# A change to a kernel

A Trainium2 kernel in Tile. Each change is traced through the code before it is run; then its result is given, and at the end why.

## The inputs

From the reference program:

~~~python
D_MODEL = 1024
BATCH = 1
SEQ = 256
DEPTH = 2
D_CONV = D_MODEL
CONV_GROUPS = 8
SHORT_CONV_K = 3
D_RNN = D_MODEL
RNN_HEADS = 4
RNN_HEAD_DIM = D_RNN // RNN_HEADS
RNN_CONV_K = 4
LRU_C = 8.0
N_BRANCH = 2
D_FF = 2816
D_IN = 3 * D_CONV + 2 * D_RNN + N_BRANCH * D_MODEL
SPLITS = (D_CONV, 2 * D_CONV, 3 * D_CONV, 3 * D_CONV + D_RNN, 3 * D_CONV + 2 * D_RNN)
ALPHA = (2.0 * DEPTH) ** 0.25
BETA = (8.0 * DEPTH) ** -0.25
LN_EPS = 1e-5
kernel_name = "hybrid_shortconv_rglru_macaron_deepnorm"
_drawn_inputs = setup_inputs
def setup_inputs(seed: int = 0) -> dict:
    key = jax.random.key(seed)
    ks = jax.random.split(key, 20)
    f32 = jnp.float32
    nrm = lambda k, shape, scale: jax.random.normal(k, shape, f32) * scale
    x = jax.random.normal(ks[0], (BATCH, SEQ, D_MODEL), f32)
    w_in = nrm(ks[1], (DEPTH, D_MODEL, D_IN), D_MODEL ** -0.5)
    b_merge = nrm(ks[2], (DEPTH, N_BRANCH * D_MODEL), 0.1)
    sc_w = nrm(ks[3], (DEPTH, SHORT_CONV_K, D_CONV), SHORT_CONV_K ** -0.5)
    rc_w = nrm(ks[4], (DEPTH, RNN_CONV_K, D_RNN), RNN_CONV_K ** -0.5)
    rc_b = nrm(ks[5], (DEPTH, D_RNN), 0.02)
    rg_w = nrm(ks[6], (DEPTH, 2, RNN_HEADS, RNN_HEAD_DIM, RNN_HEAD_DIM), RNN_HEAD_DIM ** -0.5)
    rg_b = nrm(ks[7], (DEPTH, 2, D_RNN), 0.1)
    u = jax.random.uniform(ks[8], (DEPTH, D_RNN), f32, 0.9, 0.999)
    s_a = u ** (1.0 / LRU_C)
    a_param = jnp.log(s_a) - jnp.log1p(-s_a)
    w_out_conv = nrm(ks[9], (DEPTH, D_CONV, D_MODEL), D_CONV ** -0.5)
    w_out_rnn = nrm(ks[10], (DEPTH, D_RNN, D_MODEL), D_RNN ** -0.5)
    w_o = nrm(ks[11], (DEPTH, D_MODEL, D_MODEL), BETA * D_MODEL ** -0.5)
    ffn_w1 = nrm(ks[12], (DEPTH, 2, D_MODEL, 2 * D_FF), D_MODEL ** -0.5)
    ffn_w2 = nrm(ks[13], (DEPTH, 2, D_FF, D_MODEL), BETA * D_FF ** -0.5)
    ln_g = 1.0 + nrm(ks[14], (DEPTH, 3, D_MODEL), 0.02)
    ln_b = nrm(ks[15], (DEPTH, 3, D_MODEL), 0.02)
    return {"x": x, "w_in": w_in, "b_merge": b_merge, "sc_w": sc_w, "rc_w": rc_w,
            "rc_b": rc_b, "rg_w": rg_w, "rg_b": rg_b, "a_param": a_param,
            "w_out_conv": w_out_conv, "w_out_rnn": w_out_rnn, "w_o": w_o,
            "ffn_w1": ffn_w1, "ffn_w2": ffn_w2, "ln_g": ln_g, "ln_b": ln_b}
def setup_inputs(seed=0):
    import zlib
    import numpy as np
    out = dict(_drawn_inputs(seed))
    spreads = {}
    factors = {'b_merge': 5.035, 'rc_b': 3.927, 'rg_b': 8.0}
    for name, (base, spread) in spreads.items():
        noise = np.random.default_rng([zlib.crc32(name.encode()), seed]).standard_normal(out[name].shape)
        drawn = base * np.exp(spread * noise) if base else spread * noise
        out[name] = __import__('jax').numpy.asarray(drawn.astype(out[name].dtype))
    for name, factor in factors.items():
        out[name] = (out[name] * factor).astype(out[name].dtype)
    return out
~~~

## The kernel

This version passes the check below.

~~~python
import math
from contextlib import ExitStack, nullcontext
import concourse.bass as bass
import concourse.tile as tile
from concourse import mybir
from concourse.masks import make_identity
from concourse._compat import with_exitstack
F32 = mybir.dt.float32
F32R = mybir.dt.float32r
AF = mybir.ActivationFunctionType
ALU = mybir.AluOpType
P = 128
NBUF = 6
NRAW = 4
NSLOT = 14
LAG = 3
LOOK = 6
WARM = 8
NFILL = 2
AHEAD = 400
MIX = [
    (t.rstrip("0123"), int(t[-1]) if t[-1].isdigit() else 0)
    for t in (
        "c0 x0 v0 x1 x2 x3 rg0 c1 rg1 b0 v1 rg2 b1 rg3 sqrt c2 v2 b2 c3 v3 b3 lru0 gb0 lru1 "
        "wc0 wc1 wc2 lru2 wc3 ga0 ga1 lru3 ga2 ga3 y0 y1 y2 y3 gb1 gb2 gb3 wr0 wr1 wr2 wr3"
    ).split()
]
class Unit:
    def __init__(self, srcs, shape):
        self.srcs, self.shape = srcs, shape
@with_exitstack
def trunk_kernel(
    ctx: ExitStack,
    tc: tile.TileContext,
    x: bass.AP,
    w_in: bass.AP,
    b_merge: bass.AP,
    sc_w: bass.AP,
    rc_w: bass.AP,
    rc_b: bass.AP,
    rg_w: bass.AP,
    rg_b: bass.AP,
    a_param: bass.AP,
    w_out_conv: bass.AP,
    w_out_rnn: bass.AP,
    w_o: bass.AP,
    ffn_w1: bass.AP,
    ffn_w2: bass.AP,
    ln_g: bass.AP,
    ln_b: bass.AP,
    out: bass.AP,
):
    nc = tc.nc
    _, S, D = x.shape
    DEPTH = w_in.shape[0]
    DFF = ffn_w2.shape[2]
    NT = S // P
    KD = D // P
    KF = DFF // P
    NPF = KF // 2
    ALPHA = (2.0 * DEPTH) ** 0.25
    EPS = 1e-5
    GC = math.sqrt(2.0 / math.pi)
    NPAIR = KD // 2
    const = ctx.enter_context(tc.tile_pool(name="const", bufs=1))
    praw = ctx.enter_context(tc.tile_pool(name="praw", bufs=NRAW))
    phi = ctx.enter_context(tc.tile_pool(name="phi", bufs=NBUF))
    plo = ctx.enter_context(tc.tile_pool(name="plo", bufs=NBUF))
    act = ctx.enter_context(tc.tile_pool(name="act", bufs=NSLOT))
    small = ctx.enter_context(tc.tile_pool(name="small", bufs=4))
    pw = ctx.enter_context(tc.tile_pool(name="pw", bufs=8, space=bass.MemoryType.PSUM))
    def slot(name, dt=F32):
        return act.tile([P, 2, S], dt, tag="s", name=name)
    def bank(name):
        return pw.tile([P, 512], F32, tag="w", name=name)
    def f(ap):
        return ap.bitcast(F32)
    ident = const.tile([P, P], F32, name="ident")
    xtok = const.tile([P, NT, D], F32, name="xtok")
    xh = const.tile([P, KD, S], F32R, name="xh")
    xl = const.tile([P, KD, S], F32R, name="xl")
    yh = const.tile([P, KD * S + 128], F32R, name="yh")
    yl = const.tile([P, KD * S + 128], F32R, name="yl")
    gB = const.tile([P, D], F32, name="gB")
    bB = const.tile([P, D], F32, name="bB")
    NV = 13 * KD
    O_BM, O_SC, O_RC, O_RB, O_RG, O_A = 0, 2 * KD, 5 * KD, 9 * KD, 10 * KD, 12 * KD
    vec = const.tile([P, DEPTH, NV], F32, name="vec")
    hbm = const.tile([P, DEPTH, 2 * KD], F32, name="hbm")
    hrg = const.tile([P, DEPTH, 2 * KD], F32, name="hrg")
    sp2 = const.tile([P, DEPTH, KD], F32, name="sp2")
    tiny = const.tile([P, 1], F32, name="tiny")
    mhalf = const.tile([P, 1], F32, name="mhalf")
    def load_x(hh):
        for t in range(NT):
            cols = slice(hh * 512, (hh + 1) * 512)
            nc.sync.dma_start(out=xtok[:, t, cols], in_=x[0, t * P : (t + 1) * P, cols])
    rows = []
    def load_vectors():
        r = slot("rows")[:NV, :, :P]
        for src, o, n in (
            (b_merge, O_BM, 2 * KD),
            (sc_w.rearrange("l k d -> l (k d)"), O_SC, 3 * KD),
            (rc_w.rearrange("l k d -> l (k d)"), O_RC, 4 * KD),
            (rc_b, O_RB, KD),
            (rg_b.rearrange("l k d -> l (k d)"), O_RG, 2 * KD),
            (a_param, O_A, KD),
        ):
            nc.sync.dma_start(out=r[o : o + n], in_=src.rearrange("l (r p) -> r l p", p=P))
        rows.extend(r[:, l, :] for l in range(DEPTH))
    def vectors_pe():
        ps = bank("vps")
        for l in range(DEPTH):
            nc.tensor.transpose(ps[:, l * NV : (l + 1) * NV], rows[l], ident[:NV, :NV])
        nc.scalar.copy(vec.rearrange("p l v -> p (l v)"), ps[:, : DEPTH * NV])
    def vectors_post():
        nc.vector.tensor_scalar_mul(hbm, vec[:, :, O_BM : O_BM + 2 * KD], 0.5)
        nc.vector.tensor_scalar_mul(hrg, vec[:, :, O_RG : O_RG + 2 * KD], 0.5)
        a = vec[:, :, O_A : O_A + KD]
        shp = [P, DEPTH, KD]
        t = {n: const.tile(shp, F32, name=f"sp_{n}") for n in ("na", "e", "base", "d", "q", "acc")}
        nc.vector.scalar_tensor_tensor(t["na"], a, -1.0, a, op0=ALU.mult, op1=ALU.min)
        nc.gpsimd.memset(t["base"], math.e)
        nc.gpsimd.tensor_tensor(t["e"], t["base"], t["na"], op=ALU.pow)
        nc.vector.tensor_scalar_add(t["d"], t["e"], 2.0)
        nc.vector.reciprocal(t["d"], t["d"])
        nc.vector.tensor_mul(t["d"], t["d"], t["e"])
        nc.vector.tensor_mul(t["q"], t["d"], t["d"])
        nc.vector.tensor_scalar_mul(t["acc"], t["q"], 1.0 / 19)
        for n in (17, 15, 13, 11, 9, 7, 5, 3):
            nc.vector.scalar_tensor_tensor(
                t["acc"], t["acc"], 1.0 / n, t["q"], op0=ALU.add, op1=ALU.mult
            )
        nc.vector.scalar_tensor_tensor(t["acc"], t["acc"], 1.0, t["d"], op0=ALU.add, op1=ALU.mult)
        nc.vector.tensor_scalar(t["na"], a, -1.0, 0.0, op0=ALU.mult, op1=ALU.max)
        nc.vector.scalar_tensor_tensor(
            t["na"], t["acc"], 2.0, t["na"], op0=ALU.mult, op1=ALU.add
        )
        nc.vector.tensor_scalar_mul(sp2, t["na"], 2.0)
    units = []
    last_mm = [None]
    gate = [None, 0]
    def unit(srcs, shape):
        units.append(Unit(srcs, shape))
        return units[-1]
    def unit_a(w, c0):
        return unit([(0, w[:, c0 : c0 + 256].rearrange("(k p) c -> p k c", p=P))], (KD, 256))
    def unit_b(w, q):
        return unit([(0, w[q * 256 : (q + 1) * 256, :].rearrange("(k p) c -> p k c", p=P))], (2, D))
    def unit_half(parts, h):
        n = 512 // len(parts)
        srcs = []
        for i, (w, c0) in enumerate(parts):
            s = w[h * 512 : (h + 1) * 512, c0 : c0 + n].rearrange("(k p) c -> p k c", p=P)
            srcs.append((i * n, s))
        return unit(srcs, (4, 512))
    def load_unit(u, parts=1):
        u.raw = praw.tile([P, 2048], F32, tag="raw", name="raw")
        u.hi = phi.tile([P, 2048], F32R, tag="hi", name="hi")
        u.lo = plo.tile([P, 2048], F32R, tag="lo", name="lo")
        view = lambda t: t.rearrange("p (a b) -> p a b", b=u.shape[-1])
        u.h, u.l = view(u.hi), view(u.lo)
        n = u.shape[0] // parts
        for i in range(parts):
            ks = slice(i * n, (i + 1) * n)
            for c0, src in u.srcs:
                u.load = nc.sync.dma_start(out=view(u.raw)[:, ks, c0 : c0 + src.shape[-1]], in_=src[:, ks])
    def high(u, i=0, parts=1, copy=None):
        part = slice(i * 2048 // parts, (i + 1) * 2048 // parts)
        (copy or nc.scalar.copy)(u.hi[:, part], u.raw[:, part])
    def low(u, i=0, parts=1):
        part = slice(i * 2048 // parts, (i + 1) * 2048 // parts)
        with tc.issue_after(gate[0]) if gate[1] else nullcontext():
            nc.vector.tensor_sub(u.lo[:, part], u.raw[:, part], f(u.hi[:, part]))
        gate[1] = max(gate[1] - 1, 0)
    def emit_unit(u):
        load_unit(u)
        high(u)
        low(u)
    def mm(ps, lhs, rhs, first, last):
        last_mm[0] = nc.tensor.matmul(ps, lhs, rhs, start=first, stop=last).ins
        return last_mm[0]
    def mm_cols(ps, u, c, xs, first=True, last=True):
        for k, ah, al in xs:
            mm(ps, u.h[:, k, c : c + P], ah, first and k == xs[0][0], False)
        for k, ah, al in xs:
            mm(ps, u.h[:, k, c : c + P], al, False, False)
        for k, ah, al in xs:
            mm(ps, u.l[:, k, c : c + P], ah, False, last and k == xs[-1][0])
    def row(t, k, n, shift=0):
        return t[:, shift + k * S : shift + (k + n) * S]
    def split(name, v, j=NPAIR, shift=0):
        if j < NPAIR:
            h, lo = (row(t, 2 * j, 2, shift).rearrange("p (a b) -> p a b", b=S) for t in (yh, yl))
        else:
            h, lo = slot(name + "h", F32R), slot(name + "l", F32R)
        nc.scalar.copy(h, v)
        nc.vector.tensor_sub(lo, v, f(h))
        return h, lo
    steps = []
    def step(pe=None, post=None, free=0, need=()):
        steps.append((pe, post, free, need))
    def x_pairs():
        return [(k, xh[:, k, :], xl[:, k, :]) for k in range(KD)]
    def warm_up(n):
        ps = bank("warm")
        for i in range(n):
            nc.tensor.matmul(ps, warm[:, :P], warm, start=True, stop=True)
    def turn(t, hh):
        ps = bank("xT")
        for i in range(4):
            c = 4 * hh + i
            nc.tensor.transpose(ps[:, i * P : (i + 1) * P], xtok[:, t, c * P : (c + 1) * P], ident)
        v = ps.rearrange("p (k s) -> p k s", s=P)
        dh = xh[:, 4 * hh : 4 * hh + 4, t * P : (t + 1) * P]
        dl = xl[:, 4 * hh : 4 * hh + 4, t * P : (t + 1) * P]
        nc.scalar.copy(dh, v)
        return dl, v, dh
    def rest(dl, v, dh):
        return nc.vector.tensor_sub(dl, v, f(dh))
    def transpose_x(t, hh):
        return rest(*turn(t, hh))
    def load_gb(l, n, behind):
        with tc.issue_after(behind.load.ins):
            nc.sync.dma_start(out=gB, in_=ln_g[l, n : n + 1, :].broadcast_to([P, D]))
            nc.sync.dma_start(out=bB, in_=ln_b[l, n : n + 1, :].broadcast_to([P, D]))
    def layer_norm(t, acc, c, last):
        st = small.tile([P, len(acc), 6], F32, tag="st", name="st")
        mv = small.tile([P, 2], F32, tag="mv", name="mv")
        rs = small.tile([P, 1], F32, tag="rs", name="rs")
        z = xtok[:, t, :]
        for i, (c0, n, ps) in enumerate(acc):
            zc = z[:, c0 : c0 + n]
            nc.vector.scalar_tensor_tensor(zc, ps, c, zc, op0=ALU.mult, op1=ALU.add)
            nc.vector.bn_stats(st[:, i, :], zc)
        nc.vector.bn_aggr(mv, st)
        nc.vector.tensor_scalar_add(rs, mv[:, 1:2], EPS)
        nc.gpsimd.tensor_tensor(rs, rs, mhalf, op=ALU.pow)
        for hh in range(2):
            s_ = slice(hh * 512, (hh + 1) * 512)
            nc.vector.scalar_tensor_tensor(z[:, s_], z[:, s_], mv[:, 0:1], gB[:, s_], op0=ALU.subtract, op1=ALU.mult)
            nc.vector.scalar_tensor_tensor(z[:, s_], z[:, s_], rs, bB[:, s_], op0=ALU.mult, op1=ALU.add)
            if last:
                nc.sync.dma_start(out=out[0, t * P : (t + 1) * P, s_], in_=z[:, s_])
            elif t == 0:
                transpose_x(t, hh)
    def form_b(us, stat, c, l, n, last):
        Q = len(us)
        cuts = [[(0, 512), (512, 512)] for _ in range(NT)]
        if last:
            cuts[NT - 1] = [(0, 512), (512, 256), (768, 256)]
        acc = {}
        def pe(q, t, i):
            c0, n_ = cuts[t][i]
            if q == 0:
                acc[t, i] = bank("acc")[:, :n_]
            for kk in range(2):
                sh, sl = stat(q, kk, t)
                wh, wl = us[q].h[:, kk, c0 : c0 + n_], us[q].l[:, kk, c0 : c0 + n_]
                mm(acc[t, i], sh, wh, q == 0 and kk == 0, False)
                mm(acc[t, i], sl, wh, False, False)
                mm(acc[t, i], sh, wl, False, q == Q - 1 and kk == 1)
        for q in range(Q - LAG):
            step(lambda q=q: [pe(q, t, i) for t in range(NT) for i in range(len(cuts[t]))],
                 (lambda: load_gb(l, n, us[0])) if q == 0 else None, 1, [us[q]])
        for t in range(NT):
            for i in range(len(cuts[t])):
                for q in range(Q - LAG, Q):
                    free = int(last and t == NT - 1 and i == len(cuts[t]) - 1)
                    step(lambda q=q, t=t, i=i: pe(q, t, i), None, free, [us[q]])
            def norm(t=t):
                with tc.high_priority(offset=AHEAD):
                    layer_norm(t, [(*cuts[t][i], acc[t, i]) for i in range(len(cuts[t]))], c, last)
            step(None, norm)
    def filler(us, post, tokens_first):
        ps, behind = {}, [None]
        nb = len(us) // 2
        def pe(t, b, h, lo_=0, hi_=3):
            if h == 0 and lo_ == 0:
                ps[t, b] = bank("fill")
            u, p_, o = us[2 * b + h], ps[t, b], t * P
            ks = [4 * h + kk for kk in range(4)]
            for n, (x_, w_) in list(enumerate(((xh, u.h), (xl, u.h), (xh, u.l))))[lo_:hi_]:
                for kk, k in enumerate(ks):
                    ins = mm(p_, x_[:, k, o : o + P], w_[:, kk, :], n == 0 and k == 0, n == 2 and k == KD - 1)
            behind[0] = ins
        def turn_second():
            with tc.high_priority(offset=AHEAD), tc.issue_after(behind[0]):
                transpose_x(1, 0)
                gate[:] = [transpose_x(1, 1).ins, LAG]
        def opening():
            for t in range(NT):
                ps[t, 0] = bank("fill")
            def go(h, i, act, w, last=False):
                for t in range(NT):
                    for kk in (2 * i, 2 * i + 1):
                        k = 4 * h + kk
                        first = act is xh and w is us[0].h and k == 0
                        mm(ps[t, 0], act[:, k, t * P : (t + 1) * P], w[:, kk, :], first, last and k == KD - 1)
            with tc.manual_schedule(engines={nc.tensor.engine, nc.scalar.engine, nc.vector.engine}):
                warm_up(WARM)
                xs = [turn(t, 0) for t in range(NT)]
                warm_up(WARM // 2 - 1)
                rest(*xs[0])
                for h in range(2):
                    u = us[h]
                    for i in range(2):
                        high(u, i, 2, nc.vector.tensor_copy if h + i == 0 else None)
                        go(h, i, xh, u.h)
                        if h + i == 0:
                            rest(*xs[1])
                        if (h, i) == (0, 1):
                            xs = [turn(t, 1) for t in range(NT)]
                        if h == 1 and i == 0:
                            for x_ in xs:
                                rest(*x_)
                        low(u, i, 2)
                        go(h, i, xl, u.h)
                        go(h, i, xh, u.l, last=True)
        order = [(t, b, h) for t in range(NT) for b in range(nb) for h in range(2)]
        if not tokens_first:
            step(opening, lambda: [post(t, 0, ps[t, 0]) for t in range(NT)], 2, us[:2])
            order = [(t, b, h) for b in range(1, nb) for h in range(2) for t in range(NT)]
        for i, (t, b, h) in enumerate(order):
            if tokens_first and i == len(order) // 2 - 1:
                step(lambda t=t, b=b, h=h: pe(t, b, h, 0, 2))
                step(turn_second, None, LAG)
                step(lambda t=t, b=b, h=h: pe(t, b, h, 2, 3), lambda t=t, b=b: post(t, b, ps[t, b]), 0, [us[2 * b + h]])
                continue
            step(lambda t=t, b=b, h=h: pe(t, b, h), (lambda t=t, b=b: post(t, b, ps[t, b])) if h == 1 else None,
                 int(t == 1), [us[2 * b + h]])
        step(None, lambda: nc.scalar.mul(xtok, xtok, ALPHA))
    def ffn(l, i, n, last):
        w1, w2 = ffn_w1[l, i], ffn_w2[l, i]
        hs = {}
        opens = (l, i) == (0, 0)
        nfill = NFILL if opens else 1
        fill = [unit_half([(w1, 256 * b), (w1, DFF + 256 * b)], h) for b in range(nfill) for h in range(2)]
        ga, up = {}, {}
        for j in range(nfill, NPF):
            ga[j] = unit_a(w1, 256 * j)
            up[j] = unit_a(w1, DFF + 256 * j)
        us = [unit_b(w2, q) for q in range(NPF)]
        def swish(g, u, shape, name):
            v = slot(name)
            o = v.rearrange("p a b -> p (a b)")[:, : shape]
            nc.scalar.activation(o, g, AF.Tanh, scale=0.5)
            nc.vector.scalar_tensor_tensor(o, o, 1.0, g, op0=ALU.add, op1=ALU.mult)
            nc.vector.tensor_mul(o, o, u)
            return v
        tok = {}
        def post_fill(t, b, ps):
            tok[t, b] = swish(ps[:, 0:256], ps[:, 256:512], 256, "hf")
        filler(fill, post_fill, not opens)
        def fill_transposes(b):
            ps = bank("hT")
            h, lo = slot("h0h", F32R), slot("h0l", F32R)
            for t in range(NT):
                v = tok[t, b].rearrange("p a b -> p (a b)")
                for c in range(2):
                    with tc.issue_after(last_mm[0]):
                        nc.tensor.transpose(
                            ps[:, c * S + t * P : c * S + (t + 1) * P], v[:, c * P : (c + 1) * P], ident
                        )
            p3 = ps.rearrange("p (c s) -> p c s", s=S)
            nc.scalar.copy(h, p3)
            nc.vector.tensor_sub(lo, p3, f(h))
            hs[b] = h, lo
        banks = {}
        def pe(j, which, u):
            b = bank("gu")
            banks[j, which] = b
            for c in range(2):
                mm_cols(b[:, c * S : (c + 1) * S], u, c * P, x_pairs())
        def post(j):
            v = swish(banks[j, 0], banks[j, 1], 512, "hv")
            hs[j] = split("h", v, j - 5 if 5 <= j < 9 else NPAIR, 16)
        for j in range(nfill, NPF):
            step(lambda j=j: pe(j, 0, ga[j]), None, 1, [ga[j]])
            if 1 <= j - nfill <= nfill:
                step(lambda b=j - nfill - 1: fill_transposes(b))
            step(lambda j=j: pe(j, 1, up[j]), lambda j=j: post(j), 1, [up[j]])
        form_b(us, lambda q, kk, t: [v[:, kk, t * P : (t + 1) * P] for v in hs[q]], 0.25, l, n, last)
    def mixer(l, n):
        w = w_in[l]
        fill = [unit_half([(w, 3 * D)], h) for h in range(2)]
        cols = {"c": (w, D), "v": (w, 2 * D), "b": (w, 0), "x": (w, 3 * D), "y": (w, 4 * D), "ga": (w, 5 * D), "gb": (w, 6 * D),
                "wc": (w_out_conv[l], 0), "wr": (w_out_rnn[l], 0)}
        U = {}
        for key, j in MIX:
            if key in cols and (key, j) not in (("x", 0), ("x", 1)):
                U[key, j] = unit_a(cols[key][0], cols[key][1] + 256 * j)
            elif (key, j) == ("rg", 0):
                for g in range(2):
                    U["rg", g] = unit(
                        [(0, rg_w[l, g].rearrange("h (i p) j -> p (h i) j", p=P))], (2 * NPAIR, 256)
                    )
        us = [unit_b(w_o[l], q) for q in range(NPAIR)]
        V = lambda o, c: vec[:, l, o + c : o + c + 1]
        T = {}
        B = {}
        def post_fill(t, b, ps):
            T["xt", t, b] = slot("xt").rearrange("p a b -> p (a b)")
            nc.scalar.copy(T["xt", t, b], ps)
        filler(fill, post_fill, True)
        def x_transposes(j):
            B["x", j] = bank("x")
            for c in range(2):
                for t in range(NT):
                    o = (j % 2) * 256 + c * P
                    with tc.issue_after(last_mm[0]):
                        nc.tensor.transpose(
                            B["x", j][:, c * S + t * P : c * S + (t + 1) * P], T["xt", t, j // 2][:, o : o + P], ident
                        )
        def proj(key, j):
            b = bank(key)
            B[key, j] = b
            for c in range(2):
                mm_cols(b[:, c * S : (c + 1) * S], U[key, j], c * P, x_pairs())
        def ch(b, c):
            return b[:, c * S : (c + 1) * S]
        def post_x(j):
            ps, xc = B["x", j], slot("xc")
            for c in range(2):
                g = 2 * j + c
                nc.scalar.activation(
                    xc[:, c, :], ch(ps, c), AF.Identity, scale=V(O_RC + 3 * KD, g), bias=V(O_RB, g)
                )
                for d in (1, 2, 3):
                    nc.vector.scalar_tensor_tensor(
                        xc[:, c, d:], ch(ps, c)[:, : S - d], V(O_RC + (3 - d) * KD, g), xc[:, c, d:],
                        op0=ALU.mult, op1=ALU.add,
                    )
            T["xc", j] = xc
            with tc.high_priority(offset=AHEAD):
                T["xs", j] = split("xc", xc, j)
        def post_c(j):
            T["cs", j] = slot("cs")
            nc.scalar.copy(T["cs", j].rearrange("p a b -> p (a b)"), B["c", j])
        def post_v(j):
            cv, o = T["cs", j], slot("cvc")
            flat = cv.rearrange("p a b -> p (a b)")
            nc.vector.tensor_mul(flat, flat, B["v", j])
            for c in range(2):
                g = 2 * j + c
                nc.scalar.activation(o[:, c, :], cv[:, c, :], AF.Copy, scale=V(O_SC + 2 * KD, g))
                for d in (1, 2):
                    nc.vector.scalar_tensor_tensor(
                        o[:, c, d:], cv[:, c, : S - d], V(O_SC + (2 - d) * KD, g), o[:, c, d:],
                        op0=ALU.mult, op1=ALU.add,
                    )
            T["cvc", j] = o
        def post_b(j):
            o = T["cvc", j].rearrange("p a b -> p (a b)")
            nc.vector.tensor_mul(o, o, B["b", j])
            T["yc", j] = split("yc", T["cvc", j], j)
        def rg(g, hd):
            b = bank("rg")
            B["rg", g] = b
            h, lo = T["xs", hd]
            for c in range(2):
                mm_cols(ch(b, c), U["rg", g], c * P, [(2 * hd + i, h[:, i, :], lo[:, i, :]) for i in range(2)])
        def post_rg(hd):
            ti, s = slot("ti"), slot("s")
            for c in range(2):
                ck = 2 * hd + c
                nc.scalar.activation(
                    ti[:, c, :], ch(B["rg", 0], c), AF.Tanh, scale=0.5, bias=hrg[:, l, ck : ck + 1]
                )
            for c in range(2):
                ck = 2 * hd + c
                nc.scalar.activation(
                    s[:, c, :], ch(B["rg", 1], c), AF.Tanh, scale=0.5, bias=hrg[:, l, KD + ck : KD + ck + 1]
                )
            for c in range(2):
                ck = 2 * hd + c
                sp = sp2[:, l, ck : ck + 1]
                nc.scalar.activation(s[:, c, :], s[:, c, :], AF.Tanh, scale=sp, bias=sp)
            xc = T["xc", hd]
            nc.vector.scalar_tensor_tensor(xc, ti, 1.0, xc, op0=ALU.add, op1=ALU.mult)
            T["s", hd] = s
        def sqrt_all():
            for hd in range(NPAIR):
                T["y", hd] = slot("y")
                nc.scalar.activation(T["y", hd], T["s", hd], AF.Sqrt, bias=tiny)
        def lru(hd):
            s, y, e = T["s", hd], T["y", hd], T["xc", hd]
            d, q, a = slot("d"), slot("q"), slot("a")
            nc.scalar.activation(q, y, AF.Square)
            nc.vector.scalar_tensor_tensor(d, s, 1.0, y, op0=ALU.add, op1=ALU.mult)
            nc.vector.reciprocal(d, d)
            nc.vector.tensor_add(q, q, s)
            nc.vector.tensor_mul(q, q, d)
            nc.scalar.activation(a, q, AF.Square)
            nc.vector.scalar_tensor_tensor(a, s, 1.0, a, op0=ALU.add, op1=ALU.mult)
            nc.scalar.activation(a, a, AF.Copy, scale=-0.5, bias=1.0)
            nc.vector.tensor_mul(q, q, e)
            nc.vector.tensor_copy(q[:, :, 0:1], e[:, :, 0:1])
            for c in range(2):
                nc.vector.tensor_tensor_scan(d[:, c, :], a[:, c, :], q[:, c, :], 0.0, op0=ALU.mult, op1=ALU.add)
            T["h", hd] = d
        def post_y(j):
            ps, v = B["y", j], slot("gv")
            o = v.rearrange("p a b -> p (a b)")
            nc.scalar.activation(o, ps, AF.Square)
            nc.scalar.activation(o, o, AF.Copy, scale=0.044715, bias=1.0)
            nc.vector.tensor_mul(o, o, ps)
            nc.scalar.activation(o, o, AF.Tanh, scale=GC)
            nc.vector.scalar_tensor_tensor(o, o, 1.0, ps, op0=ALU.add, op1=ALU.mult)
            nc.vector.tensor_mul(v, v, T["h", j])
            T["yr", j] = split("yr", v, j)
        def gate(key, j, o):
            t = slot(key)
            for c in range(2):
                ck = o + 2 * j + c
                nc.scalar.activation(
                    t[:, c, :], ch(B[key, j], c), AF.Tanh, scale=0.5, bias=hbm[:, l, ck : ck + 1]
                )
            T[key, j] = t
        def out_proj(key, src, j):
            b = bank(key)
            B[key, j] = b
            xs = [(k, row(yh, k, 1), row(yl, k, 1)) for k in range(KD)]
            for c in range(2):
                for part in (xs,) if src == "yc" else (xs[: KD - 2], xs[KD - 2 :]):
                    mm_cols(ch(b, c), U[key, j], c * P, part, part[0][0] == 0, part[-1][0] == KD - 1)
        def post_wc(j):
            T["ya", j] = slot("ya")
            nc.scalar.copy(T["ya", j].rearrange("p a b -> p (a b)"), B["wc", j])
        def post_ga(j):
            gate("ga", j, 0)
            y = T["ya", j]
            nc.vector.scalar_tensor_tensor(y, T["ga", j], 1.0, y, op0=ALU.add, op1=ALU.mult)
        def post_gb(j):
            gate("gb", j, KD)
        def post_wr(j):
            m = T["gb", j]
            t = m.rearrange("p a b -> p (a b)")
            nc.vector.scalar_tensor_tensor(t, t, 1.0, B["wr", j], op0=ALU.add, op1=ALU.mult)
            nc.vector.scalar_tensor_tensor(m, m, 0.25, T["ya", j], op0=ALU.mult, op1=ALU.add)
            T["m", j] = split("m", m)
        post = {"x": post_x, "c": post_c, "v": post_v, "b": post_b, "rg": post_rg, "y": post_y, "wc": post_wc,
                "ga": post_ga, "gb": post_gb, "wr": post_wr}
        for key, j in MIX:
            after = lambda key=key, j=j: post[key](j)
            if key == "sqrt":
                step(None, sqrt_all)
            elif key == "lru":
                step(None, lambda j=j: lru(j))
            elif key == "x" and j < 2:
                step(lambda j=j: x_transposes(j), after)
            elif key == "rg":
                step(lambda j=j: (rg(0, j), rg(1, j)), after, 2 * int(j == NPAIR - 1), [U["rg", 0], U["rg", 1]])
            elif key in ("wc", "wr"):
                src = {"wc": "yc", "wr": "yr"}[key]
                step(lambda key=key, j=j, src=src: out_proj(key, src, j), after, 1, [U[key, j]])
            else:
                step(lambda key=key, j=j: proj(key, j), after, 1, [U[key, j]])
        form_b(us, lambda q, kk, t: [v[:, kk, t * P : (t + 1) * P] for v in T["m", q]], 0.5, l, n, False)
    for l in range(DEPTH):
        ffn(l, 0, 0, False)
        mixer(l, 1)
        ffn(l, 1, 2, l == DEPTH - 1)
    nc.scalar.preload_act_table(AF.Tanh)
    make_identity(nc, ident)
    warm = act.tile([P, 2 * S], F32R, tag="s", name="warm")
    nc.vector.memset(f(warm), 1.0)
    nc.vector.memset(tiny, 1e-30)
    nc.vector.memset(mhalf, -0.5)
    for hh in range(2):
        load_x(hh)
        load_unit(units[hh], 2)
    done, freed = 2, 0
    for i, (pe, post, free, need) in enumerate(steps):
        while i and done < min(len(units), freed + LOOK):
            emit_unit(units[done])
            done += 1
            if done == 4:
                load_vectors()
        if pe:
            pe()
        if post:
            post()
        freed += free
        if i == 2:
            vectors_pe()
            vectors_post()
_INS = ["x", "w_in", "b_merge", "sc_w", "rc_w", "rc_b", "rg_w", "rg_b", "a_param",
        "w_out_conv", "w_out_rnn", "w_o", "ffn_w1", "ffn_w2", "ln_g", "ln_b"]
_OUTS = [((1, 256, 1024), "float32")]
def kernel(**inputs):
    import numpy as _np
    import concourse.bacc as _bacc
    import concourse.tile as _tile
    from concourse import mybir as _mybir
    from concourse.bass_utils import run_bass_kernel_spmd as _run
    nc = _bacc.Bacc("TRN2", target_bir_lowering=False, num_devices=1)
    arrays, args = {}, []
    for name in _INS:
        a = _np.ascontiguousarray(inputs[name])
        arrays[f"in_{name}_dram"] = a
        args.append(nc.dram_tensor(f"in_{name}_dram", a.shape, _mybir.dt.from_np(a.dtype), kind="ExternalInput").ap())
    for i, (shape, dtype) in enumerate(_OUTS):
        dt = _mybir.dt.from_np(_np.dtype(dtype))
        args.append(nc.dram_tensor(f"out_{i}_dram", shape, dt, kind="ExternalOutput").ap())
    with _tile.TileContext(nc) as tc:
        trunk_kernel(tc, *args)
    r = _run(nc, [arrays], core_ids=[0])
    got = tuple(r.results[0][f"out_{i}_dram"] for i in range(len(_OUTS)))
    return got[0]
~~~

## The check

Each version is built for the chip and then run in the instruction-level simulator with its race detector on. The run must end, and the outputs must be finite and agree with the reference within bounds. A version can fail by a data race, a semaphore race, a deadlock, NaN or inf, wrong values, a read of memory that it has not written, or a refusal by the build. The simulator fills memory that was never written with NaN and refuses most reads of bytes that still belong to an earlier tile. Tile gives a tile its slot at its first write; tiles of one tag take their slots in the order in which the code first writes them, while other ready work may be reordered; a deadlock over slots is found when the kernel is built.

## Change 1, to the kernel above

~~~diff
--- before.py
+++ after.py
@@ -11,8 +11,10 @@
 ALU = mybir.AluOpType
 P = 128
 NBUF = 6
-NRAW = 4
-NSLOT = 14
+NRAW = 3
+NSLOT = 15
+PAD = 128
+OFF = 112
 LAG = 3
 LOOK = 6
 WARM = 8
@@ -21,13 +23,13 @@
 MIX = [
     (t.rstrip("0123"), int(t[-1]) if t[-1].isdigit() else 0)
     for t in (
-        "c0 x0 v0 x1 x2 x3 rg0 c1 rg1 b0 v1 rg2 b1 rg3 sqrt c2 v2 b2 c3 v3 b3 lru0 gb0 lru1 "
-        "wc0 wc1 wc2 lru2 wc3 ga0 ga1 lru3 ga2 ga3 y0 y1 y2 y3 gb1 gb2 gb3 wr0 wr1 wr2 wr3"
+        "c0 x0 x1 v0 x2 x3 rg0 c1 rg1 b0 v1 rg2 b1 rg3 c2 v2 b2 c3 v3 b3 sqrt lru0 lru1 "
+        "wc0 wc1 wc2 lru2 wc3 ga0 ga1 lru3 ga2 ga3 y0 y1 y2 y3 gb2 gb3 gb0 gb1 wr0 wr1 wr2 wr3"
     ).split()
 ]
 class Unit:
     def __init__(self, srcs, shape):
-        self.srcs, self.shape = srcs, shape
+        self.srcs, self.shape, self.off = srcs, shape, 0
 @with_exitstack
 def trunk_kernel(
     ctx: ExitStack,
@@ -153,11 +155,13 @@
         for i, (w, c0) in enumerate(parts):
             s = w[h * 512 : (h + 1) * 512, c0 : c0 + n].rearrange("(k p) c -> p k c", p=P)
             srcs.append((i * n, s))
-        return unit(srcs, (4, 512))
+        u = unit(srcs, (4, 512))
+        u.off = OFF
+        return u
     def load_unit(u, parts=1):
         u.raw = praw.tile([P, 2048], F32, tag="raw", name="raw")
-        u.hi = phi.tile([P, 2048], F32R, tag="hi", name="hi")
-        u.lo = plo.tile([P, 2048], F32R, tag="lo", name="lo")
+        u.hi = phi.tile([P, 2048 + PAD], F32R, tag="hi", name="hi")[:, u.off : u.off + 2048]
+        u.lo = plo.tile([P, 2048 + PAD], F32R, tag="lo", name="lo")[:, u.off : u.off + 2048]
         view = lambda t: t.rearrange("p (a b) -> p a b", b=u.shape[-1])
         u.h, u.l = view(u.hi), view(u.lo)
         n = u.shape[0] // parts
@@ -244,7 +248,7 @@
                 nc.sync.dma_start(out=out[0, t * P : (t + 1) * P, s_], in_=z[:, s_])
             elif t == 0:
                 transpose_x(t, hh)
-    def form_b(us, stat, c, l, n, last):
+    def form_b(us, stat, c, l, n, last, between=None):
         Q = len(us)
         cuts = [[(0, 512), (512, 512)] for _ in range(NT)]
         if last:
@@ -263,6 +267,8 @@
         for q in range(Q - LAG):
             step(lambda q=q: [pe(q, t, i) for t in range(NT) for i in range(len(cuts[t]))],
                  (lambda: load_gb(l, n, us[0])) if q == 0 else None, 1, [us[q]])
+            if q == 1 and between:
+                step(between)
         for t in range(NT):
             for i in range(len(cuts[t])):
                 for q in range(Q - LAG, Q):
@@ -340,7 +346,8 @@
         for j in range(nfill, NPF):
             ga[j] = unit_a(w1, 256 * j)
             up[j] = unit_a(w1, DFF + 256 * j)
-        us = [unit_b(w2, q) for q in range(NPF)]
+        qs = list(range(nfill, NPF - LAG)) + list(range(nfill)) + list(range(NPF - LAG, NPF))
+        us = [unit_b(w2, q) for q in qs]
         def swish(g, u, shape, name):
             v = slot(name)
             o = v.rearrange("p a b -> p (a b)")[:, : shape]
@@ -377,18 +384,19 @@
             hs[j] = split("h", v, j - 5 if 5 <= j < 9 else NPAIR, 16)
         for j in range(nfill, NPF):
             step(lambda j=j: pe(j, 0, ga[j]), None, 1, [ga[j]])
-            if 1 <= j - nfill <= nfill:
-                step(lambda b=j - nfill - 1: fill_transposes(b))
             step(lambda j=j: pe(j, 1, up[j]), lambda j=j: post(j), 1, [up[j]])
-        form_b(us, lambda q, kk, t: [v[:, kk, t * P : (t + 1) * P] for v in hs[q]], 0.25, l, n, last)
+        def first_blocks():
+            for b in range(nfill):
+                fill_transposes(b)
+        form_b(us, lambda q, kk, t: [v[:, kk, t * P : (t + 1) * P] for v in hs[qs[q]]], 0.25, l, n, last, first_blocks)
     def mixer(l, n):
         w = w_in[l]
-        fill = [unit_half([(w, 3 * D)], h) for h in range(2)]
+        fill = [unit_half([(w, 6 * D)], h) for h in range(2)]
         cols = {"c": (w, D), "v": (w, 2 * D), "b": (w, 0), "x": (w, 3 * D), "y": (w, 4 * D), "ga": (w, 5 * D), "gb": (w, 6 * D),
                 "wc": (w_out_conv[l], 0), "wr": (w_out_rnn[l], 0)}
         U = {}
         for key, j in MIX:
-            if key in cols and (key, j) not in (("x", 0), ("x", 1)):
+            if key in cols and (key, j) not in (("gb", 0), ("gb", 1)):
                 U[key, j] = unit_a(cols[key][0], cols[key][1] + 256 * j)
             elif (key, j) == ("rg", 0):
                 for g in range(2):
@@ -400,17 +408,17 @@
         T = {}
         B = {}
         def post_fill(t, b, ps):
-            T["xt", t, b] = slot("xt").rearrange("p a b -> p (a b)")
-            nc.scalar.copy(T["xt", t, b], ps)
+            T["gt", t] = slot("gt").rearrange("p a b -> p (a b)")
+            nc.scalar.copy(T["gt", t], ps)
         filler(fill, post_fill, True)
-        def x_transposes(j):
-            B["x", j] = bank("x")
+        def gb_transposes(j):
+            B["gb", j] = bank("gb")
             for c in range(2):
                 for t in range(NT):
                     o = (j % 2) * 256 + c * P
                     with tc.issue_after(last_mm[0]):
                         nc.tensor.transpose(
-                            B["x", j][:, c * S + t * P : c * S + (t + 1) * P], T["xt", t, j // 2][:, o : o + P], ident
+                            B["gb", j][:, c * S + t * P : c * S + (t + 1) * P], T["gt", t][:, o : o + P], ident
                         )
         def proj(key, j):
             b = bank(key)
@@ -484,21 +492,21 @@
                 T["y", hd] = slot("y")
                 nc.scalar.activation(T["y", hd], T["s", hd], AF.Sqrt, bias=tiny)
         def lru(hd):
-            s, y, e = T["s", hd], T["y", hd], T["xc", hd]
-            d, q, a = slot("d"), slot("q"), slot("a")
-            nc.scalar.activation(q, y, AF.Square)
-            nc.vector.scalar_tensor_tensor(d, s, 1.0, y, op0=ALU.add, op1=ALU.mult)
+            s, q, e = T["s", hd], T["y", hd], T["xc", hd]
+            d = slot("d")
+            nc.vector.scalar_tensor_tensor(d, s, 1.0, q, op0=ALU.add, op1=ALU.mult)
+            nc.scalar.activation(q, q, AF.Square)
             nc.vector.reciprocal(d, d)
             nc.vector.tensor_add(q, q, s)
             nc.vector.tensor_mul(q, q, d)
-            nc.scalar.activation(a, q, AF.Square)
-            nc.vector.scalar_tensor_tensor(a, s, 1.0, a, op0=ALU.add, op1=ALU.mult)
-            nc.scalar.activation(a, a, AF.Copy, scale=-0.5, bias=1.0)
+            nc.scalar.activation(d, q, AF.Square)
+            nc.vector.scalar_tensor_tensor(d, s, 1.0, d, op0=ALU.add, op1=ALU.mult)
+            nc.scalar.activation(d, d, AF.Copy, scale=-0.5, bias=1.0)
             nc.vector.tensor_mul(q, q, e)
             nc.vector.tensor_copy(q[:, :, 0:1], e[:, :, 0:1])
             for c in range(2):
-                nc.vector.tensor_tensor_scan(d[:, c, :], a[:, c, :], q[:, c, :], 0.0, op0=ALU.mult, op1=ALU.add)
-            T["h", hd] = d
+                nc.vector.tensor_tensor_scan(s[:, c, :], d[:, c, :], q[:, c, :], 0.0, op0=ALU.mult, op1=ALU.add)
+            T["h", hd] = s
         def post_y(j):
             ps, v = B["y", j], slot("gv")
             o = v.rearrange("p a b -> p (a b)")
@@ -547,8 +555,8 @@
                 step(None, sqrt_all)
             elif key == "lru":
                 step(None, lambda j=j: lru(j))
-            elif key == "x" and j < 2:
-                step(lambda j=j: x_transposes(j), after)
+            elif key == "gb" and j < 2:
+                step(lambda j=j: gb_transposes(j), after)
             elif key == "rg":
                 step(lambda j=j: (rg(0, j), rg(1, j)), after, 2 * int(j == NPAIR - 1), [U["rg", 0], U["rg", 1]])
             elif key in ("wc", "wr"):
@@ -576,7 +584,8 @@
             emit_unit(units[done])
             done += 1
             if done == 4:
-                load_vectors()
+                with tc.high_priority(offset=AHEAD), tc.issue_after(units[3].load.ins):
+                    load_vectors()
         if pe:
             pe()
         if post:
~~~

### Trace

1. Hunks in order.
- `NRAW` 4→3 (tag raw), `NSLOT` 14→15 (tag s), new `PAD`, `OFF`.
- `MIX` reordered: `x1` before `v0`, `sqrt` after `b3`, gb steps last.
- `Unit.off`; `unit_half` sets it to 112; hi/lo tiles become 2176 wide, viewed at the offset.
- `form_b` gains `between`, run after q=1.
- `ffn`: w2 units follow `qs`; `fill_transposes` (bank hT, two slots) moves into `form_b`.
- `mixer`: filler takes columns 6D; tiles `gt`; `gb_transposes`; x0, x1 get units.
- `lru`: in place on y and s, one new slot.
- Dispatch test `key == "gb"`.
- `load_vectors` ordered behind `units[3].load`.

2. Does SBUF still fit? Bytes per partition in the old version:
- const: 512 + 3×8192 + 2×8704 + 2×4096 + 832 + 256 + 64 + 64 + 384 = 52288.
- raw 32768, hi and lo 98304, act 28672, small about 640.
- Total about 212672.

The Trainium skill's page "SBUF — State Buffer" gives about 208 KiB usable. The change is raw −8192, hi/lo +12×512 = +6144, act +2048, which nets to 0. A row of 8704 bytes is a multiple of 32. The total stays about 212672.

3. The offset view. 112 + 2048 = 2160 ≤ 2176, and the start at byte 448 is a multiple of the 4-byte element. `high` writes through `u.hi[:, part]` and `low` through `u.lo[:, part]`, and the matmuls read `view(u.hi)` and `view(u.lo)`, the same 2048 columns. The 128 pad columns have no reader.

4. Slots in the opening FFN (`nfill` = 2). Do the longer-lived `tok` tiles exhaust tag s?
- `warm` is released after the opening and `rows` after `vectors_pe` at i = 2.
- Four `tok` tiles are held until `first_blocks`.
- `split("h", ...)` uses yh/yl for j = 5..8 and two slots for j = 2, 3, 4, 9, 10.
- At `post(2)`: 4 + hv + 2 = 7.
- At `post(9)`: 4 + 6 + 3 = 13.
- At `post(10)`: 4 + 8 + hv + h + l = 15, exactly `NSLOT`; hv then drops, leaving 14.
- `qs` = [2..7, 0, 1, 8, 9, 10]. q=0 and q=1 consume `hs[2]` and `hs[3]`, so 10 remain.
- `fill_transposes(0)` takes 2 and frees 2 `tok`; b=1 does the same.

Each allocation waits only on releases written earlier in the code.

5. Other FFNs (`nfill` = 1). Two `tok` tiles plus `hs[1..4]` and `hs[9]` give 12, and `post(10)` adds 3, again 15. `qs` = [1..7, 0, 8, 9, 10]; q=0,1 free `hs[1]`, `hs[2]` before `between`. The mixer's `T["m"]` tiles are last read in the preceding `form_b`, so none is carried over.

6. Are the w2 rows paired with the right hidden block? `us[q] = unit_b(w2, qs[q])` and `hs[qs[q]]` use the same index. `hs[0]` is first looked up at q = 6 (opening) or q = 7, after `step(between)` at q = 1 has set it. `qs` is a permutation of 0..10, and the start and stop flags follow the position q.

PSUM: 4 acc banks (5 when `last`) plus one or two hT, at most 6 of 8. The Trainium skill's page "PSUM — Partial Sum Buffer" says a first write clears bits only in its own bank. hT is a separate tile, so the open accumulations are untouched. The removed step had `free` 0, as has the new one.

7. Mixer slots, live count after each step:
- gt0, gt1: 2; c0 3; x0 4; x1 5; v0 peak 6, then 5; x2 6; x3 7.
- rg0 peak 9, then 8; c1 9; rg1 10; b0 9; v1 9; rg2 peak 11, then 10; b1 9; rg3 10.
- c2..b3 peak 12, back to 10 (2 gt, 4 xc, 4 s).
- `sqrt_all` adds 4: 14. `lru0` adds d: 15, then frees d, y0, xc0: 12.
- lru1 10; wc0..wc2 13; lru2 peak 14, then 11; wc3 12; ga steps peak 13; lru3 10.
- y0..y3 down to 6; gb2, gb3, gb0, gb1 up to 10, gt freed: 8.
- Each wr takes 2 and frees 2.

The peak is 15, and lru0's releases need no further slot.

8. yh/yl reuse under the new order. Pair j holds `xs` (written in x_j, read by rg_j), then `yc` (b_j), then `yr` (y_j). b0 follows rg0, b1 follows rg1, b2 and b3 follow rg3. All b precede wc0, all y follow wc3, and all y precede wr0. Every overwrite comes after its last reader.

9. `lru` arithmetic, with q = y on entry:
- d = (s+1)·y is written before `activation(q, q, Square)`; Tile tracks that write-after-read across VectorE and ScalarE.
- d = 1/d, then q = (y²+s)·d.
- d = q² follows the last read of 1/d; then d = 1 − 0.5(s+1)q², the old a.
- The scan writes s from d and q, after the last read of s.

`T["h"] = s` holds the old result. `T["y", hd]` has no other reader, since `post_y` uses `B["y", j]`.

10. gb path. `unit_half([(w, 6*D)], h)` has n = 512, covering gb0 (0..255) and gb1 (256..511). `post_fill` writes all 512 columns of `T["gt", t]` for t = 0, 1. For j=1, c=1, o = 384, so the read is 384:512, written to bank columns 256 + t·128. All four quarters of the bank are written before `gate` reads with bias index KD + 2j + c. x0 and x1 fall to `proj` with `U["x", j]` at 3D + 256j, now created.

11. Unit look-ahead. Mixer units: fill 0–1, c0 2, x0 3, x1 4, v0 5, x2 6, x3 7, rg 8–9, c1 10, b0 11, v1 12, b1 13. After x3 `freed` is 8, so units up to 13 are emitted, six live. c1 frees one, and unit 14 takes that slot while 8 and 9 stay until rg3 frees two. gb0 and gb1 have no unit and `free` 0, so the counts still balance.

12. Three raw slots. Units 0 and 1 load first and their `low` runs in `opening`; unit 2 takes the third slot, and unit 3 waits for unit 0's release. The gated `low` calls follow `transpose_x(1, 1)`, which needs no raw slot. `units[3].load` exists at `done == 4`, and the rows DMAs feed only `vectors_pe`, on which unit 3 does not depend. No cycle forms.

13. Weighing. Space is unchanged in bytes, indices pair up, and each new name is written before it is read. The riskiest places are the allocations that reach exactly 15 slots, the `lo` slot in `post(10)` and `d = slot("d")` in `lru0`; `NSLOT = 15` closes both, and `if q == 1 and between` delays the next allocations until two `hs` pairs are freed. The version is expected to build and pass.

Verdict before the run: it passes the check (chance of passing: 85 in 100).

### Result

The version passed the check.

## Why change 1 passed

A near version deadlocked:

~~~text
DeadlockException: Deadlock detected!
Tile cvc_2792 (needed by I-2794, InstActivation from kernel.py::454) is waiting for a slot of tag 's' of pool 'act' (bufs=15); all of that tag's slots are held by cs_2735, gt_1864, gt_1897, s_2317, s_2409, s_2565, s_2658, xc_2012, xc_2078, xc_2207, xc_2273, y_2678, y_2680, y_2682, y_2684.
Tile hi_3120 (needed by I-3123, InstTensorCopy from kernel.py::174) is waiting for a slot of tag 'hi' (without tag= or offset=, a tile's tag is its name) of pool 'phi' (bufs=6); all of that tag's slots are held by hi_2738, hi_2801, hi_2859, hi_2916, hi_2979, hi_3037.
[cut]
~~~

From that version to this one:

~~~diff
--- before.py
+++ after.py
@@ -24,5 +24,5 @@
     (t.rstrip("0123"), int(t[-1]) if t[-1].isdigit() else 0)
     for t in (
-        "c0 x0 x1 v0 x2 x3 rg0 c1 rg1 b0 v1 rg2 b1 rg3 sqrt c2 v2 b2 c3 v3 b3 lru0 lru1 "
+        "c0 x0 x1 v0 x2 x3 rg0 c1 rg1 b0 v1 rg2 b1 rg3 c2 v2 b2 c3 v3 b3 sqrt lru0 lru1 "
         "wc0 wc1 wc2 lru2 wc3 ga0 ga1 lru3 ga2 ga3 y0 y1 y2 y3 gb2 gb3 gb0 gb1 wr0 wr1 wr2 wr3"
     ).split()
~~~

The tightest place is tag `s` of pool `act`, 15 slots after the change. The rule: a tile gets its slot at its first write, tiles of one tag are first written in code order, and a slot returns only after its tile's last use. The change holds the two `gt` tiles from `post_fill` until `gb_transposes` near the end of `MIX`. After `rg3`, ten slots are live: 2 `gt`, 4 `xc`, 4 `s`. With `c3 v3 b3 sqrt lru0`, each c/v/b triple peaks at 12 and returns to 10, `sqrt_all` brings 14, and `d = slot("d")` takes the fifteenth; `lru0` then frees `d`, `y` and `xc`.

The near version ran `rg3 sqrt c2 v2`. The four `y` tiles give 14, `slot("cs")` in `post_c(2)` gives 15, and `slot("cvc")` in `post_v(2)` waits. The message lists those fifteen holders. `cs` is last read after `cvc` is first written, and `xc` and `y` are freed only by `lru`, whose `d` comes after `cvc`, while `s` carries the scan result on and is freed later still, by `post_y`. The `hi` wait likely follows from that stall. The build found it, so no program reached a chip. The original kernel had the same `sqrt c2 v2` order, but its `xt` tiles were freed by `x1`, so its mixer peaked at 14 of 14. Chip behaviour of this version: not run.

The trace in hindsight. Step 7 decided it: ten slots after `rg3`, 14 after `sqrt_all`, 15 at `lru0`. The near version's message confirms the ten as 2 `gt`, 4 `xc`, 4 `s`. The words "gb steps last" in step 1 are inexact, since the four `wr` steps follow them. Step 13 credits `NSLOT = 15` but does not name the move of `sqrt` behind `b3`, without which 15 slots deadlock. Step 2 rested on an approximate size for the `small` pool ("about 640") and on a limit given only as about 208 KiB; the net growth of 0 bytes and the successful build settle it. The pass also settles the zero-margin counts at `post(10)` in steps 4 and 5 and the three raw slots in step 12.

To carry over. When a Tile change lengthens the life of tiles in a shared tag or reorders the steps that allocate from it, count live slots step by step in code order. At each peak, check that some holder's last reader does not itself depend, directly or through other work, on the allocation that would wait: by data, by the order of first writes in any tag, by a slot, or by an order that the kernel sets, such as `issue_after`; other ready work may be reordered.
